# A change to a kernel

A Trainium2 kernel in Tile. Each change is traced through the code before it is run; then its result is given, and at the end why.

## The inputs

From the reference program:

~~~python
D_MODEL = 1024
BATCH = 1
SEQ = 512
DEPTH = 1
CTX_LEN = 256
GRID_W = 64
ATTN_HEADS = 8
ATTN_KV_HEADS = 2
ATTN_GROUP = ATTN_HEADS // ATTN_KV_HEADS
HEAD_DIM = 128
ROPE_AXIS_DIM = HEAD_DIM // 2
ROPE_THETA = 10000.0
Q_BLOCK = 128
GDN_HEADS = 8
GDN_DK = 128
GDN_DV = 128
GDN_CHUNK = 64
SHORT_CONV = 3
D_FF = 2816
FFN_CONV = 3
NORM_EPS = 1e-6
ATTN_Q_W = ATTN_HEADS * HEAD_DIM
ATTN_KV_W = ATTN_KV_HEADS * HEAD_DIM
GDN_QK_W = GDN_HEADS * GDN_DK
GDN_V_W = GDN_HEADS * GDN_DV
GDN_CONV_W = 2 * GDN_QK_W + GDN_V_W
IN_SPLITS = (ATTN_KV_W, ATTN_KV_W, GDN_CONV_W, 2 * GDN_HEADS, 2 * GDN_HEADS, ATTN_Q_W, GDN_V_W, 2 * D_MODEL)
CTX_COLS = 2 * ATTN_KV_W + GDN_CONV_W + 4 * GDN_HEADS
IN_COLS = CTX_COLS + ATTN_Q_W + GDN_V_W + 2 * D_MODEL
kernel_name = 'hybrid_gqa_gdn_convffn_prefix_block'
_drawn_inputs = setup_inputs
def setup_inputs(seed: int = 0) -> dict:
    key = jax.random.key(seed)
    ks = jax.random.split(key, 22)
    f32 = jnp.float32
    def dense(k, shape, fan_in, s=1.0):
        return s * (fan_in ** -0.5) * jax.random.normal(k, shape, f32)
    dt = jnp.exp(jax.random.uniform(ks[10], (DEPTH, 2, GDN_HEADS), f32,
                                    minval=math.log(1e-3), maxval=math.log(1e-1)))
    return {
        'x': jax.random.normal(ks[0], (BATCH, SEQ, D_MODEL), f32),
        'c': jax.random.normal(ks[1], (BATCH, D_MODEL), f32),
        'ctx': jax.random.normal(ks[2], (BATCH, CTX_LEN, D_MODEL), f32),
        'c_ctx': jax.random.normal(ks[3], (D_MODEL,), f32),
        'w_mod': dense(ks[4], (DEPTH, D_MODEL, 6 * D_MODEL), D_MODEL, 0.5),
        'b_mod': 0.02 * jax.random.normal(ks[5], (DEPTH, 6 * D_MODEL), f32),
        'w_in': dense(ks[6], (DEPTH, D_MODEL, IN_COLS), D_MODEL),
        'q_norm_w': 1.0 + 0.05 * jax.random.normal(ks[7], (DEPTH, HEAD_DIM), f32),
        'k_norm_w': 1.0 + 0.05 * jax.random.normal(ks[8], (DEPTH, HEAD_DIM), f32),
        'conv_qkv_w': dense(ks[9], (DEPTH, SHORT_CONV, GDN_CONV_W), SHORT_CONV),
        'a_log': jnp.log(jax.random.uniform(ks[11], (DEPTH, 2, GDN_HEADS), f32, minval=1.0, maxval=16.0)),
        'dt_bias': dt + jnp.log(-jnp.expm1(-dt)),
        'gdn_norm_w': 1.0 + 0.05 * jax.random.normal(ks[12], (DEPTH, GDN_DV), f32),
        'w_pa': dense(ks[13], (DEPTH, ATTN_Q_W, D_MODEL), ATTN_Q_W),
        'w_pd': dense(ks[14], (DEPTH, GDN_V_W, D_MODEL), GDN_V_W),
        'w_out': dense(ks[15], (DEPTH, D_MODEL, D_MODEL), D_MODEL),
        'w_up': dense(ks[16], (DEPTH, D_MODEL, 2 * D_FF), D_MODEL),
        'ffn_conv_w': dense(ks[17], (DEPTH, FFN_CONV, 2 * D_FF), FFN_CONV),
        'ffn_conv_b': 0.02 * jax.random.normal(ks[18], (DEPTH, 2 * D_FF), f32),
        'w_down': dense(ks[19], (DEPTH, D_FF, D_MODEL), D_FF),
        'final_norm_w': 1.0 + 0.05 * jax.random.normal(ks[20], (D_MODEL,), f32),
    }
def setup_inputs(seed=0):
    import zlib
    import numpy as np
    out = dict(_drawn_inputs(seed))
    spreads = {}
    factors = {'ctx': 5.821,
     'c_ctx': 3.131,
     'b_mod': 2.933,
     'q_norm_w': 8.0,
     'k_norm_w': 8.0,
     'gdn_norm_w': 8.0,
     'ffn_conv_b': 8.0}
    for name, (base, spread) in spreads.items():
        noise = np.random.default_rng([zlib.crc32(name.encode()), seed]).standard_normal(out[name].shape)
        drawn = base * np.exp(spread * noise) if base else spread * noise
        out[name] = jnp.asarray(drawn.astype(out[name].dtype))
    for name, factor in factors.items():
        out[name] = (out[name] * factor).astype(out[name].dtype)
    return out
~~~

## The kernel

This version passes the check below. Parts that the changes do not touch are left out, as marked.

~~~python
from contextlib import ExitStack
import concourse.bass as bass
import concourse.tile as tile
from concourse import mybir
F32 = mybir.dt.float32
F32R = mybir.dt.float32r
AF = mybir.ActivationFunctionType
ALU = mybir.AluOpType
AX = mybir.AxisListType
PSUM = bass.MemoryType.PSUM
DRAM = bass.MemoryType.DRAM
P = 128
D = 1024
# ... lines 14 to 17 left out
DFF = 2816
NFF = DFF // P
EPS = 1e-6
HD = 128
NH = 8
NP = 4
BIG = 1e30
NG, NX = 4, 1
NRM = "dve"
SOLVE = 2500000
POPS = (1, 3, 5, 7)
CHUNK, WK, W0, W1, RI, RS, RO = 1, 24, 66, 0, 3.0, 2.8, 2.0
# ... lines 30 to 35 stand in the diff
ORD = 'd4 g0 x0 x1 x2 x3 m0 x4 x5 x6 x7 x8 a1 x9 x10 x11 y0 b1 p0 m1 y1 p1 g2 p2 m2 y2 p3 g3 q4 m3 y3 r4 p5 p6 p7'
RK = 1.0
HB = 2
WS = [1.0, 1.0, 1.0]
WY = [2.0, 2.4, 0.8, 0.8, 1.0, 2.4]
TG = 1
WHB = 3
PMB = 1
XV, YV = 4, 0
NS = 2
MPA, MPD = .25, .14
DA = '203242'
# ... lines 48 to 67 left out
C_ID, C_ONE, C_MS, C_MI, C_TRI = 0, 128, 256, 512, 768
# ... lines 69 to 71 left out
def hybrid_layer_body(tc, x, ctxt, xT, consts, cols, rows, w_mod1, w_mod2, w_av, w_aq, w_cm, w_pa, w_pd, w_out,
                      w_up, w_down, outT, dbg=None):
    nc = tc.nc
    V, A, G, SP = nc.vector, nc.scalar, nc.gpsimd, nc.sync
    pinned = [False]
    class Ordered:
        def matmul(self, *a, **k):
            i = nc.tensor.matmul(*a, **k)
            return tc.keep_in_program_order(i) if pinned[0] else i
        def transpose(self, *a, **k):
            i = nc.tensor.transpose(*a, **k)
            return tc.keep_in_program_order(i) if pinned[0] else i
    T = Ordered()
    class Pairs(list):
        def __getitem__(self, i):
            if not isinstance(i, tuple):
                return list.__getitem__(self, i)
            return list.__getitem__(self, i[1] // 2)[:, i[1] % 2, i[2]]
    es = ExitStack()
# ... lines 91 to 98 stand in the diff
        else:
            (eng or V).tensor_scalar(out=out, in0=a, scalar1=s1, scalar2=s2, op0=op0, op1=op1)
# ... lines 101 to 107 stand in the diff
    def mm3(ps, wh, wl, xh, xl, k, n):
        T.matmul(ps, wh, xh, start=(k == 0), stop=False)
        T.matmul(ps, wh, xl, start=False, stop=False)
        T.matmul(ps, wl, xh, start=False, stop=(k == n - 1))
    def mm(ps, a, b, start=True, stop=True):
        T.matmul(ps, a, b, start=start, stop=stop)
    with es:
        cp = es.enter_context(tc.tile_pool(name="cp", bufs=1))
        dp = es.enter_context(tc.tile_pool(name="dp", bufs=1, space=DRAM))
        ws = es.enter_context(tc.tile_pool(name="ws", bufs=2))
        ps_es = ExitStack()
# ... lines 119 to 128 left out
        cr = es.enter_context(tc.tile_pool(name="cr", bufs=1, side="right"))
        cst = cr.tile([P, C_TRI], F32, name="cst")
        with sooner():
            SP.dma_start(cst[:, 0:C_MS], consts[:, 0:C_MS])
        ident = cst[:, C_ID:C_ID + 128]
        ones = cst[:, C_ONE:C_ONE + 128]
        msk_s = (cst[:, C_MS:C_MS + 128], cst[:, C_MS + 128:C_MS + 256])
# ... lines 136 to 138 left out
        with sooner():
            SP.dma_start(col, cols)
        for o in (8, 32):
            ts(col[:, S_BMOD + o:S_BMOD + o + 8], col[:, S_BMOD + o:S_BMOD + o + 8], 1.0, ALU.add)
        mhalf = cp.tile([P, 32], F32, name="mhalf")
        V.memset(mhalf, -0.5)
        half6 = cpad[:, S_END:S_END + 6]
        G.memset(half6, 0.5)
        epss = {v: cpad[:, S_END + 6 + i:S_END + 7 + i] for i, v in enumerate((1.0, 4.0, 512.0))}
        for v, t in epss.items():
            G.memset(t, v * EPS)
        mod = cr.tile([P, 48], F32, name="mod")
        modc = cp.tile([P, 16], F32, name="modc")
        def rsqrt(out, a, s, eps):
            n = a.shape[1]
            ts(out, a, s, ALU.mult, eps, ALU.add)
            tt(out, out, mhalf[:, 0:n], ALU.pow, G)
# ... lines 156 to 166 left out
        flat = lambda t: t.rearrange("p a b -> p (a b)")
        def load_w(src, nk=KT, pool=None, bufs=OH, n=None):
# ... lines 169 to 172 left out
            with first() if pool is None else ExitStack():
                SP.dma_start(raw[:, 0:n], src)
                act(hi[:, 0:n], raw[:, 0:n])
                tt(lo[:, 0:n], raw[:, 0:n], hi[:, 0:n], ALU.subtract, G if pinned[0] and POOLW else V)
            return hi, lo
        def gemm(ps, w, xh, xl, k0=0, n=KT, tot=KT):
            hi, lo = w
            for k in range(n):
                ks = slice(k * P, k * P + P)
                mm3(ps, hi[:, ks], lo[:, ks], xh[:, k0 + k, :], xl[:, k0 + k, :], k0 + k, tot)
        tdr = [dp.tile([P, NL], F32, name=f"tdr{i}") for i in range(2 * KT)]
        gdr = [dp.tile([P, NL], F32, name=f"gdr{i}") for i in range(NH)]
        gamdr = dp.tile([96, P], F32, name="gamdr")
        kTd = [dp.tile([P, NA], F32, name=f"kTd{i}") for i in range(NH)]
# ... lines 187 to 192 stand in the diff
        gam = cr.tile([P, 96], F32, name="gam")
        ngam = cp.tile([P, 96], F32, name="ngam")
        eg = cp.tile([P, 96], F32, name="eg")
        kdec = cp.tile([P, 96], F32, name="kdec")
        hks = [(cp if i else cr).tile([P, 6], F32, name=f"hk{i}") for i in range(NH)]
        glast = cp.tile([P, 96], F32, name="glast")
        qsc = [cp.tile([P, 8], F32, name=f"qsc{i}") for i in range(4)]
        rkk = [cp.tile([P, 6], F32, name=f"rkk{i}") for i in range(NH)]
        rkq = [cp.tile([P, 4], F32, name=f"rkq{i}") for i in range(NH)]
        hx_es = ExitStack()
        hxp = hx_es.enter_context(tc.tile_pool(name="hxp", bufs=1, side="right"))
        hxH = hxp.tile([P, KT, NL], F32R, name="hxH")
# ... lines 205 to 215 left out
        def gemm_steps(ps, w, xh, xl, n=KT, k0=0, tot=KT):
            hi, lo = w
            ch = chunk[0] * NL // ps.shape[1]
            for k in range(n):
                ks = slice(k * P, k * P + P)
# ... lines 221 to 226 left out
        def conv_taps(t1, tile_idx, ps, o, m):
            cw = col[:, S_CW + 3 * tile_idx:S_CW + 3 * tile_idx + 3]
            with first():
                act(t1[:, o:o + m], ps[:, 0:m], AF.Copy, scale=cw[:, 1:2])
                stt(t1[:, o + 1:o + m], ps[:, 0:m - 1], cw[:, 0:1], t1[:, o + 1:o + m], ALU.mult, ALU.add)
                stt(t1[:, o:o + m - 1], ps[:, 1:m], cw[:, 2:3], t1[:, o:o + m - 1], ALU.mult, ALU.add)
        def conv_silu(out, t1, n):
            with first():
                act(out[:, 0:n], t1[:, 0:n], AF.Tanh, scale=0.5)
                stt(out[:, 0:n], out[:, 0:n], 1.0, t1[:, 0:n], ALU.add, ALU.mult)
# ... lines 237 to 246 left out
        def tokens(h, part, src):
# ... lines 248 to 252 left out
            def piece(c0, m):
                pb = xbank()
                for i in range(m):
                    transpose(pb[:, i, :], src[:, (c0 + i) * P:(c0 + i + 1) * P])
                with first():
                    if part == 1:
                        act(o[:, c0 * P:(c0 + m) * P], flat(pb)[:, 0:m * P])
                    if part != 2:
                        for i in range(m):
                            act(pb[:, i, :], pb[:, i, :], AF.Square, accum_out=kss[:, c0 + i:c0 + i + 1])
                    if part == 2:
                        for i in range(c0, c0 + m):
                            act(o[:, i * P:(i + 1) * P], pb[:, i - c0, :], AF.Copy, scale=hks[h][:, i:i + 1])
            def finish():
                with first():
                    if part != 0:
                        SP.dma_start((None, ktd, vtd)[part][h], o)
                    if part != 2:
                        rr, q = (rkq, rkk)[part][h], (128.0, 1.0)[part]
                        act(rr, kss[:, 0:n], AF.Identity, scale=q, bias=epss[4 * q])
                        tt(rr, rr, mhalf[:, 0:n], ALU.pow, G)
                    if part == 1:
                        act(hks[h], kss[:, 0:n], AF.Identity, scale=0.25, bias=epss[1.0])
                        tt(hks[h], hks[h], half6, ALU.pow, G)
# ... lines 277 to 282 left out
        def defer(fn, age):
            late.append((tick[0] + age, fn))
        def flush(n=99):
            while late and n:
# ... lines 287 to 292 left out
        def head_out(h, part, o):
            if part != 2:
                SP.dma_start((qTd, kTd)[part][h], o[:, 0:(NL if part == 0 else NA)])
            defer(lambda: tokens(h, part, o), (AQ, age[0], age[0])[part])
        def z_proj(h):
            ps = mbank()
            yield from gemm_steps(ps, load_w(w_cm[24 + h]), hxH, hxL)
            with first():
                tz = stp.tile([P, 512], F32, name="tz", tag="t1", bufs=2)
                act(tz, ps, AF.Tanh, scale=0.5)
                o = cbuf()
                stt(o[:, 0:NL], tz, 1.0, ps, ALU.add, ALU.mult)
                SP.dma_start(szd[h], o[:, 0:NL])
        def gate_proj(c, pool=None):
            ps = mbank()
            yield from gemm_steps(ps, load_w(w_cm[32 + c]), hxH, hxL)
            with first():
                o = pool.tile([P, NL], F32, name="go", tag="gt", bufs=2) if pool else cbuf()
                act(o[:, 0:NL], ps, AF.Tanh, scale=0.5)
                SP.dma_start(tdr[c], o[:, 0:NL])
        def late_mods():
            cw = lmp[0].tile([P, D], F32, name="cw")
            ms = lmp[0].tile([P, 32], F32, name="ms")
            def row():
                return lmp[0].tile([P, D], F32, name="wl", tag="wl", bufs=2)
            SP.dma_start(cw, rows[R_C:R_END].partition_broadcast(P))
            th = row()
            act(th, cw, AF.Tanh, scale=0.5)
            stt(cw, th, 1.0, cw, ALU.add, ALU.mult)
            yield
            for j in range(24):
                wl = row()
                SP.dma_start(wl, w_mod2[j])
                tc.keep_in_program_order(V.scalar_tensor_tensor(out=wl, in0=wl, scalar=0.5, in1=cw, op0=ALU.mult, op1=ALU.mult,
                                                                accum_out=ms[:, j:j + 1]))
                if j % 8 == 7:
                    tt(mod[:, 9 + j:17 + j], ms[:, j - 7:j + 1], col[:, S_BMOD + 9 + j:S_BMOD + 17 + j], ALU.add)
                yield
        def gate_mods(pool, fs):
            two_rows = lambda: fs.tile([P, 2, D], F32, name="wl2", tag="ot")
            cw = pool.tile([P, D], F32, name="cw2")
            ms = pool.tile([P, 8], F32, name="ms2")
            SP.dma_start(cw, rows[R_C:R_END].partition_broadcast(P))
            th = two_rows()
            act(th[:, 0], cw, AF.Tanh, scale=0.5)
            stt(cw, th[:, 0], 1.0, cw, ALU.add, ALU.mult)
            yield
            for j in range(0, 8, 2):
                wl = two_rows()
                SP.dma_start(wl, w_mod2[24 + j:26 + j].rearrange("j p d -> p j d"))
                yield
                for i in range(2):
                    tc.keep_in_program_order(V.scalar_tensor_tensor(out=wl[:, i], in0=wl[:, i], scalar=0.5, in1=cw, op0=ALU.mult,
                                                                    op1=ALU.mult, accum_out=ms[:, j + i:j + i + 1]))
                yield
            tt(mod[:, 40:48], ms, col[:, S_BMOD + 40:S_BMOD + 48], ALU.add)
        lm_es, lmp, mods, mcount = ExitStack(), [], late_mods(), [0.0]
        def more_mods(rate):
            mcount[0] += rate
            while mcount[0] >= 1:
                mcount[0] -= 1
                next(mods, None)
# ... lines 355 to 363 left out
        with m1_es:
# ... lines 365 to 368 left out
            def ordered_load(out, in_):
                i = SP.dma_start(out, in_)
                if LPIN:
                    tc.keep_in_program_order(i)
            hw = []
            for op in LORD.split():
                i = int(op[1])
                with sooner():
# ... lines 377 to 383 left out
                    else:
                        xs.append(m1.tile([P, 2, D], F32, name="xs", tag="in", bufs=WB))
# ... lines 386 to 391 left out
            with sooner():
                ordered_load(tabs.rearrange("p a b -> p (a b)"), consts[:, C_COS:C_END])
                ordered_load(wrow, rows[0:512].partition_broadcast(P))
            SP.dma_start(cst[:, C_MS:C_TRI], consts[:, C_MS:C_TRI])
            cs = m1.tile([P, 16], F32, name="cs")
            act(cs, col[:, S_C:S_C + 16], AF.Tanh, scale=0.5)
            stt(cs, cs, 1.0, col[:, S_C:S_C + 16], ALU.add, ALU.mult)
# ... lines 399 to 403 left out
            for i in range(3):
                for t in range(2):
                    act(hxH[:, 6:8, :].rearrange("p a b -> p (a b)"), xs[i][:, t, :], AF.Square, accum_out=ss[:, 2 * i + t:2 * i + t + 1])
                sl = slice(2 * i, 2 * i + 2)
                rsqrt(rs[:, sl], ss[:, sl], 1.0 / D, EPS)
# ... lines 409 to 411 left out
            wsl = lambda k: slice(k * P, k * P + P)
            def gemv(nb, k0=0, k1=KT):
# ... lines 414 to 416 left out
                for k in range(k0, k1):
                    wm, j = wms[2 * nb + k // 4], k % 2
                    if k >= int(FKS[nb]):
                        mm(ps[0:2], cs[:, 2 * k:2 * k + 2], wm[:, k % 4, :], False, k == KT - 1)
                        continue
                    if j == 0:
# ... lines 423 to 425 left out
                        tt(wml, wm[:, k % 4:k % 4 + 2, :], wmh, ALU.subtract, G if k % 4 == 0 and str(nb) in GN else V)
# ... lines 427 to 431 left out
            def mod_cols(nb, mrow):
# ... lines 433 to 435 left out
                ks = slice(2 * nb, 2 * nb + 2)
                p4 = pst.rearrange("p (s k) r -> p s k r", s=2)
                for j, md in enumerate((mod, modc)):
                    tt(m2(md, 0)[:, :, ks], p4[:, :, :, j], m2(col, S_BMOD)[:, :, ks], ALU.add)
                    tt(m2(md, 0)[:, :, ks], p4[:, :, :, 2 + j], m2(md, 0)[:, :, ks], ALU.add)
# ... lines 441 to 443 left out
            def x_cols(j):
# ... lines 445 to 452 left out
                else:
                    V.tensor_copy(dst, pt)
            def modulate(kp):
                for (hh, hl, md, pair), st in zip(sides, stash):
                    n = hh.shape[2]
                    hfs = []
                    for a in range(2):
                        k = 2 * kp + a
                        hf = m1.tile([P, n], F32, name="hf", tag="hf%d" % n, bufs=HB)
                        if n == NL or YV:
                            ts(hf, st[kp][:, a, :], md[:, 8 + k:9 + k], ALU.mult, md[:, k:k + 1], ALU.add,
                               G if YV == 2 and n < NL else V)
                        else:
                            act(hf, st[kp][:, a, :], AF.Identity, scale=md[:, 8 + k:9 + k], bias=md[:, k:k + 1])
# ... lines 467 to 471 left out
            def early_proj(k, heads=slice(0, NS)):
# ... lines 473 to 481 left out
            V.memset(wz.bitcast(F32), 0.0)
# ... lines 483 to 486 left out
            def step(what, i):
# ... lines 488 to 505 left out
                elif what in "qr":
                    early_proj(i, slice(0, 1) if what == "q" else slice(1, NS))
# ... lines 508 to 522 left out
        def decays(g1):
            rowt = g1.tile([P, 32], F32, name="rowt")
            SP.dma_start(rowt, rows[R_A:R_C].partition_broadcast(P))
            trt = g1.tile([P, 2, P], F32, name="trt")
            SP.dma_start(flat(trt), consts[:, C_TRI:C_COS])
# ... lines 528 to 536 left out
            for d in range(2):
                act(v4(beta)[:, d], psc[:, :, d * 8:d * 8 + 8].rearrange("p c h -> p h c"), AF.Tanh, scale=0.5)
                tt(v4(da)[:, d], psc[:, :, 16 + d * 8:24 + d * 8].rearrange("p c h -> p h c"),
                   rowt[:, 16 + d * 8:24 + d * 8].unsqueeze(2).to_broadcast([P, 8, 6]), ALU.add)
            ts(beta, beta, 1.0, ALU.add, 0.5, ALU.mult)
            act(rowt[:, 0:16], rowt[:, 0:16], AF.Exp)
            act(e1, da, AF.Abs)
            act(e1, e1, AF.Exp, scale=-1.0)
            ts(s1, e1, 2.0, ALU.add)
            V.reciprocal(s1, s1)
            tt(s1, s1, e1, ALU.mult)
            tt(s2, s1, s1, ALU.mult)
            ts(pl, s2, 1.0 / 15, ALU.mult)
            for c in (13, 11, 9, 7, 5, 3):
                stt(pl, pl, 1.0 / c, s2, ALU.add, ALU.mult)
            stt(pl, pl, 1.0, s1, ALU.add, ALU.mult)
            ts(pl, pl, 2.0, ALU.mult)
            stt(da, da, 0.0, pl, ALU.max, ALU.add)
            for d in range(2):
                tt(v4(da)[:, d], v4(da)[:, d], rowt[:, d * 8:d * 8 + 8].unsqueeze(2).to_broadcast([P, 8, 6]), ALU.mult)
# ... lines 557 to 564 left out
            V.tensor_copy(gam, pg[:, 0:96])
            ts(ngam, gam, -1.0, ALU.mult)
            act(eg, gam, AF.Exp)
            tt(kdec, pg[:, 128:224], gam, ALU.subtract)
            act(kdec, kdec, AF.Exp)
            act(glast, pg[:, 128:224], AF.Exp)
            yield
            pgt = xbank()[0:96, 0, :]
            T.transpose(pgt, gam, ident)
            gsb = g1.tile([96, P], F32, name="gsb")
            V.tensor_copy(gsb, pgt)
            SP.dma_start(gamdr, gsb)
# ... lines 577 to 586 left out
        with kv_es:
# ... lines 588 to 593 left out
            for (o, ti, r) in ((kA, 0, R_KW), (kB, 1, R_KS), (qA, 0, R_QW), (qB, 1, R_QS)):
                tt(v3(o), v3(tabs[:, ti, :]), wrow[:, r:r + 128].unsqueeze(1).to_broadcast([P, 4, 128]), ALU.mult, G if TG else V)
            def rope(out, src, ta, tb, tmp):
                tt(v3(out), v3(src), ta.unsqueeze(1).to_broadcast([P, 2, 128]), ALU.mult)
                b4 = tb.rearrange("p (a two f) -> p a two f", two=2, f=32)
                for hf in range(2):
                    for h in range(2):
                        s5 = src[:, h * 128:h * 128 + 128].rearrange("p (a two f) -> p a two f", two=2, f=32)
                        o5 = tmp[:, h * 128:h * 128 + 128].rearrange("p (a two f) -> p a two f", two=2, f=32)
                        tt(o5[:, :, hf, :], s5[:, :, 1 - hf, :], b4[:, :, hf, :], ALU.mult)
                tt(out, out, tmp, ALU.add)
            def columns(blk, t, qt, pt=None):
# ... lines 606 to 609 left out
                ts_ = slice(t * P, t * P + P)
                hi, lo = (KH, KL) if blk == 0 else (QH[blk - 2], QL[blk - 2])
                split(hi[:, :, ts_], lo[:, :, ts_], pt)
            pend, dec = [], decays(kvp)
            pinned[0] = KPIN
            psc = next(dec)
            for blk in range(6):
# ... lines 617 to 621 left out
                for t in range(6 if blk < 2 else 4):
# ... lines 623 to 625 left out
                    sl = slice(tk * P, tk * P + P)
                    for k in range(KT):
                        hi, lo = w2[k // wk]
                        wsl = slice((k % wk) * wn, (k % wk) * wn + wn)
# ... lines 630 to 634 left out
                    if (blk, t) in DAT:
                        next(dec, None)
                    if blk == 1:
                        split(VH[:, t, :], VL[:, t, :], pq[:, 0:256])
                        V.tensor_copy(psc[:, t, :], pq[:, 256:288])
                        continue
# ... lines 641 to 666 left out
            for i in range(FQ):
                next(fillA, None)
            pinned[0] = False
        tb_es.close()
        with at_es:
            at2 = at_es.enter_context(tc.tile_pool(name="at2", bufs=1, reuse_waits="tile"))
            aps = at_es.enter_context(tc.tile_pool(name="aps", bufs=1, space=PSUM, reuse_waits="tile"))
            def scores(h, t):
                sl = slice(t * P, t * P + P)
                pS = aps.tile([P, 1024], F32, name="pS", tag="pS")
                for (c0, n) in ((0, 512), (512, 256)):
                    o, kh, kl = pS[:, c0:c0 + n], KH[:, h // 4, c0:c0 + n], KL[:, h // 4, c0:c0 + n]
# ... lines 679 to 685 left out
            def norm(pm, r):
                if NRM == "act":
                    act(pm, pm, AF.Copy, scale=r)
                else:
                    ts(pm, pm, r, ALU.mult, eng=G if NRM == "pool" else V)
            def probs(h, t, pm):
                if t == 0:
                    hold["ao"] = at2.tile([P, NL], F32, name="ao", tag="ao", bufs=2)
                if t % 2 == 0:
                    hold["PH"] = at2.tile([P, 6, 256], F32R, name="PH", tag="PH", bufs=2)
                    hold["PL"] = at2.tile([P, 6, 256], F32R, name="PL", tag="PL", bufs=2)
                ao, PH, PL = hold["ao"], hold["PH"], hold["PL"]
                sl = slice((t % 2) * P, (t % 2) * P + P)
# ... lines 699 to 703 left out
                def values():
                    po = abank()[:, 0:256]
                    vs = slice((h // 4) * 128, (h // 4) * 128 + 128)
# ... lines 707 to 711 left out
                    if t == 3:
                        SP.dma_start(atd[h], ao)
                return values if t % 2 == 1 else None
            def softmax(h, t, pS):
                mx = at2.tile([P, 4], F32, name="mx", tag="mx", bufs=4)
                pm = at2.tile([P, NA], F32, name="pm", tag="pm", bufs=3)
                sc = qsc[h // 2][:, 2 * t + h % 2:2 * t + h % 2 + 1]
                with sooner():
                    V.tensor_reduce(out=mx[:, 0:1], in_=pS[:, 0:NA], axis=AX.X, op=ALU.max)
                    stt(mx[:, 1:2], mx[:, 0:1], -1.0, sc, ALU.mult, ALU.mult)
                    act(pm, pS[:, 0:NA], AF.Exp, scale=sc, bias=mx[:, 1:2], accum_out=mx[:, 2:3])
                with first():
# ... lines 724 to 729 stand in the diff
                pS, pms, pv = scores(0, 0), {}, None
                yield F0
# ... lines 732 to 737 stand in the diff
                    if pend:
                        columns(*pend.pop(0), xbank()[:, 0:2, :])
                    nxt = None
                    if 0 < u <= U:
                        nxt = probs(*at(u - 1), pms.pop(u - 1))
                    yield F2
                    if pv is not None:
                        pv()
                    yield F3
                    pv = nxt
            pinned[0] = PIN
            for n in attend():
                for _ in range(n):
                    next(fillA, None)
            for _ in fillA:
                pass
            chunk[0] = CHUNK
            pinned[0] = False
        ge = ExitStack()
# ... lines 757 to 759 left out
        with early():
# ... lines 761 to 764 left out
            for t in (TTm, Tm):
                G.memset(t, 0.0)
# ... lines 767 to 771 left out
        def gdn_prep(p, eng=G):
            kT = gq.tile([P, 2, NA], F32, name="kT", align_bytes=2048, tag="kT", bufs=2)
            for hh in range(2):
                SP.dma_start(kT[:, hh, :], kTd[2 * p + hh])
            g = gq.tile([P, 32], F32, name="g", tag="g", bufs=2)
            gT = gq.tile([P, 32], F32, name="gT", tag="gT", bufs=2)
            V.memset(g[:, 24:32], 0.0)
            for d in range(2):
                for hh in range(2):
                    r0 = d * 48 + (2 * p + hh) * 6
                    u = slice(12 * d + 6 * hh, 12 * d + 6 * hh + 6)
                    stt(g[:, u], beta[:, r0:r0 + 6], -1.0, rkk[2 * p + hh], ALU.mult, ALU.mult)
                    tt(g[:, u], g[:, u], rkk[2 * p + hh], ALU.mult)
            V.transpose(gT, g)
# ... lines 786 to 791 stand in the diff
                    SP.dma_start(D.rearrange("p a b -> p (a b)"),
                                 gamdr[r0:r0 + 6, :].rearrange("a b -> (a b)").partition_broadcast(P))
                    tt(D, D, msk_s[d].unsqueeze(1).to_broadcast([P, 6, P]), ALU.add, eng)
                    for c in range(6):
                        act(D[:, c, :], D[:, c, :], AF.Exp, scale=-1.0, bias=gam[:, r0 + c:r0 + c + 1])
                tt(NN[:, u, :], NN[:, u, :], Gb, ALU.add, eng)
            return [kT, gT, NN]
        def gdn_solve(pre, eng):
            kT, gT, NN = pre
            for hh in range(2):
                for (c0, n) in ((0, 4), (4, 2)):
                    pb = gks.tile([P, 4, P], F32, name="pk", tag="pk")
                    for i in range(n):
                        sl = slice((c0 + i) * P, (c0 + i + 1) * P)
                        mm(pb[:, i, :], kT[:, hh, sl], kT[:, hh, sl])
                    u = slice(hh * 6 + c0, hh * 6 + c0 + n)
                    with sooner():
                        tt(NN[:, u, :], NN[:, u, :], pb[:, 0:n, :], ALU.mult)
                    yield
            with solver():
                q4 = lambda nm: gq.tile([P, 32, 32], F32, name=nm, align_bytes=2048, tag="q4", bufs=3)
                C = q4("C")
                for b in range(4):
                    sb = slice(32 * b, 32 * b + 32)
                    V.transpose(C[sb, :, 12:24].rearrange("p j u -> p u j"), NN[sb, :, sb])
                    act(C[sb, :, 0:12], NN[sb, :, sb].rearrange("p u j -> p j u"))
                G.memset(C[:, :, 24:32], 0.0)
                X = q4("X")
                V.transpose(flat(X), flat(C))
                tt(X, X, gT.unsqueeze(2).to_broadcast([P, 32, 32]), ALU.mult)
                R = q4("R")
                G.memset(R, 0.0)
                G.memset(flat(R)[:, 0:1024:33], 1.0)
                if True:
                    for j in range(31):
# ... lines 827 to 829 left out
                        tt(pv, X[:, j, j + 1:32].unsqueeze(2).to_broadcast([P, m, n]),
                           R[:, j:j + 1, 0:n].to_broadcast([P, m, n]), ALU.mult, eng)
                        tt(R[:, j + 1:32, 0:n], R[:, j + 1:32, 0:n], pv, ALU.add, eng)
            pre.append(R)
        def gdn_solved(pre, keep, part=None):
            put = tc.keep_in_program_order if keep else lambda i: i
            with solver():
                if part != 1:
                    kT, gT, NN, R = pre
                    put(V.tensor_tensor(out=R, in0=R, in1=gT.unsqueeze(2).to_broadcast([P, 32, 32]), op=ALU.mult))
                if part != 0:
                    R = pre.pop()
                    pre += [gq.tile([P, 32, 32], F32, name=nm, align_bytes=2048, tag="q4", bufs=3) for nm in ("o_tr", "o_nt")]
                    for o, r in zip(pre[3:], (R, R.rearrange("p i k -> p k i"))):
                        put(V.transpose(o.rearrange("p u s -> p s u"), r))
        def gdn_inv(p, pre):
            kT, gT, NN, o_tr, o_nt = pre
            w3 = lambda t, c: flat(t)[:, 0:384].rearrange("p (u c) -> p u c", c=c)
            q = lambda a: slice(32 * a, 32 * a + 32)
            AB = ((0, 0, 1), (1, 1, 0), (0, 2, 3), (1, 3, 2))
            TOP = ((0, 1), (3, 2))
            HV = ((slice(0, 64), slice(64, 128)), (slice(64, 128), slice(0, 64)))
            us = (slice(0, 12), slice(12, 24))
            TT, TN = (o_tr, o_nt), (o_nt, o_tr)
            pys = [w3(pbank(), 32) for _ in AB]
            for u in range(12):
                for (d, a, b), py in zip(AB, pys):
                    mm(py[q(a), u, :], NN[q(b), u, q(a)], TT[d][q(b), 12 * d + u, :])
            with sooner():
                for i, ((d, a, b), py) in enumerate(zip(AB, pys)):
                    (V.tensor_copy if i % 2 else act)(Y1[q(a)], py[q(a)])
                for d, b in ((0, 2), (0, 3), (1, 0), (1, 1), (0, 0), (0, 1), (1, 2), (1, 3)):
                    G.tensor_copy(TTm[q(b), d, :, q(b)], TT[d][q(b), us[d], :])
# ... lines 863 to 869 left out
            with sooner():
                for (d, e, f), pz in zip(AB, pzs):
                    (act if e % 2 else V.tensor_copy)(TTm[q(e), d, :, q(f)], pz[q(e)])
                for d in range(2):
                    a, b = TOP[d]
                    V.transpose(Tm[q(b), :, 32 * (a % 2):32 * (a % 2) + 32], TTm[q(a), d, :, q(b)])
            yield WY[1]
            for hh in range(2):
                pys = [w3(pbank(), 64) for _ in range(2)]
                for u in range(6):
                    for d in range(2):
                        sA, sB = HV[d]
                        mm(pys[d][sA, u, :], NN[sB, hh * 6 + u, sA], TTm[sB, d, hh * 6 + u, sB])
                with sooner():
                    for d in range(2):
                        sA, sB = HV[d]
                        (V.tensor_copy if d else act)(Y2[hh][sA], pys[d][sA])
# ... lines 887 to 898 left out
        def gdn_load(p):
# ... lines 900 to 902 left out
            for hh in range(2):
                h = 2 * p + hh
                SP.dma_start(flat(vtok[:, 6 * hh:6 * hh + 6, :]), vtd[h])
                SP.dma_start(flat(ktok[:, 6 * hh:6 * hh + 6, :]), ktd[h])
                SP.dma_start(qT[:, hh, :], qTd[h])
            return qT, ktok, vtok
        def gdn_scan(p, pre, seqs, nxt):
# ... lines 910 to 915 left out
            def decay_mask(c):
                M2 = gpool[0].tile([P, 2, 2, P], F32, name="M2", tag="M2", bufs=4)
                for d in range(2):
                    for hh in range(2):
                        SP.dma_start(M2[:, d, hh, :], gamdr[cidx(d, hh, c), :].partition_broadcast(P))
                    tt(M2[:, d], M2[:, d], msk_i[d].unsqueeze(1).to_broadcast([P, 2, P]), ALU.add, G)
                    for hh in range(2):
                        kc = cidx(d, hh, c)
                        act(M2[:, d, hh, :], M2[:, d, hh, :], AF.Exp, bias=ngam[:, kc:kc + 1])
                return M2
            def intra(c):
                M2 = masks[c]
# ... lines 928 to 930 left out
                for d in range(2):
                    tt(M2[:, d], pb[:, 0:2, :], M2[:, d], ALU.mult)
                return M2
            masks = {c: decay_mask(c) for c in (4, 3, 5, 2)}
            PTs = {}
            for st in range(6):
# ... lines 937 to 948 left out
                for d in range(2):
                    c = seq[d][st]
                    if S[d] is not None:
                        r = gpool[0].tile([P, 2, P], F32, name="r", tag="r", bufs=2)
                        for hh in range(2):
                            u = hh * 6 + c
                            kc = cidx(d, hh, c)
                            stt(r[:, hh, :], pks[d][:, hh, :], eg[:, kc:kc + 1], vtok[:, u, :], ALU.mult, ALU.subtract)
# ... lines 957 to 965 left out
                for d in range(2):
                    c = seq[d][st]
                    if st < 5:
                        dk = gpool[0].tile([P, 2, P], F32, name="dk", tag="dk", bufs=2)
                        for hh in range(2):
                            kc = cidx(d, hh, c)
                            act(dk[:, hh, :], pds[d][:, hh, :], AF.Copy,
                                scale=kdec[:, kc:kc + 1])
                    if lat:
                        dl = gpool[0].tile([P, 2, P], F32, name="dl", tag="dl", bufs=6)
                        V.tensor_copy(dl, pds[d][:, 0:2, :])
# ... lines 977 to 979 left out
                    if st < 5:
# ... lines 981 to 986 left out
                        else:
                            for hh in range(2):
                                kc = cidx(d, hh, c)
                                stt(Sn[:, hh, :], S[d][:, hh, :], glast[:, kc:kc + 1], pu[:, hh, :], ALU.mult, ALU.add)
                    if lat:
# ... lines 992 to 994 left out
                        for hh in range(2):
                            kc = cidx(d, hh, c)
                            if st < 4:
                                act(oacc[:, hh, c - 2, :], pq[:, hh, :], AF.Copy, scale=eg[:, kc:kc + 1])
                            else:
                                stt(oacc[:, hh, c - 2, :], pq[:, hh, :], eg[:, kc:kc + 1], oacc[:, hh, c - 2, :], ALU.mult, ALU.add)
# ... lines 1001 to 1006 left out
                if st >= 4:
                    for d in range(2):
# ... lines 1009 to 1014 left out
                        tt(oacc[:, :, c - 2, :], oacc[:, :, c - 2, :], pe[:, 0:2, :], ALU.add)
            hold[p] = oacc
        def gdn_out(p):
# ... lines 1018 to 1023 left out
            for hh in range(2):
                tt(f[:, 4 * hh:4 * hh + 4], rqh(p, hh), rqh(p, hh), ALU.mult)
            tt(f, f, oss, ALU.mult)
            rsqrt(f, f, 1.0 / HD, EPS)
            for hh in range(2):
                tt(f[:, 4 * hh:4 * hh + 4], f[:, 4 * hh:4 * hh + 4], rqh(p, hh), ALU.mult)
# ... lines 1030 to 1032 left out
            for hh in range(2):
                sz = gpool[0].tile([P, NL], F32, name="sz", tag="sz", bufs=2)
                SP.dma_start(sz, szd[2 * p + hh])
# ... lines 1036 to 1038 left out
                stt(sz, flat(pb), gwh, sz, ALU.mult, ALU.mult)
                if p < 2:
                    SP.dma_start(gdr[2 * p + hh], sz)
# ... lines 1042 to 1045 left out
        def gsplit(h):
            if h % 2 == 0:
                if h < 4:
                    ts_ = [gq.tile([P, 32, 32], F32R, name="g_s", align_bytes=2048, tag="q4", bufs=3) for _ in range(2 if h == 0 else 1)]
                    if h == 2:
                        ts_.append(gq.tile([P, 12, P], F32R, name="g_n", align_bytes=2048, tag="NN", bufs=2))
                elif h == 4:
                    ts_ = [gq.tile([P, 12, P], F32R, name="g_n", align_bytes=2048, tag="NN", bufs=2),
# ... lines 1054 to 1058 left out
                ts_ = [flat(t) for t in ts_]
# ... lines 1060 to 1063 left out
        def gdn_reload():
            yield from gdn_out(2)
            for h in range(4):
                sz = gpool[0].tile([P, NL], F32, name="sz", tag="sz", bufs=2)
                SP.dma_start(sz, gdr[h])
# ... lines 1069 to 1073 left out
        with early():
            pre = gdn_prep(0, V if P0 else G)
        pas_es, y_es, yt = ExitStack(), ExitStack(), []
        gpool, ready = [], []
        def filler():
# ... lines 1079 to 1088 left out
            while late:
# ... lines 1090 to 1094 left out
            def load_at(pool, h0):
# ... lines 1096 to 1100 left out
                for i in range(4):
                    gt = atA.tile([P, NL], F32, name="gt", tag="gt", bufs=2)
                    SP.dma_start(gt, atd[h0 + i])
# ... lines 1104 to 1110 left out
            next(mods)
            atB = pas_es.enter_context(tc.tile_pool(name="atB", bufs=1, side="right", reuse_waits="tile"))
            load_at(atB, 4)
            def finish_pa(c, pa):
                ga = atA.tile([P, 512], F32, name="ga", tag="gt", bufs=2)
                SP.dma_start(ga, tdr[c])
                stt(ga, ga, 1.0, pa, ALU.add, ALU.mult)
                SP.dma_start(tdr[c], ga)
# ... lines 1119 to 1126 left out
            def finish_pd(c, pd):
                yH, yL = yt
                gd = yp.tile([P, 512], F32, name="gd", tag="gd", bufs=2)
                SP.dma_start(gd, tdr[KT + c])
                ga = yp.tile([P, 512], F32, name="ga", tag="ga", bufs=2)
                SP.dma_start(ga, tdr[c])
                stt(gd, gd, 1.0, pd, ALU.add, ALU.mult)
                tt(gd, gd, ga, ALU.add, G)
                act(yH[:, c, :], gd, AF.Copy, scale=0.5)
# ... lines 1136 to 1141 left out
        def head_steps(ps, w, xs, h):
            ks = slice(h * P, h * P + P)
            mm3(ps, w[0][:, ks], w[1][:, ks], xs[h][0], xs[h][1], h, NH)
        def head_gemm(ps, w, xs, rate):
            for h in range(NH):
                while xs[h] is None:
# ... lines 1148 to 1151 left out
        def paired(w, c, xs, finish, rate):
            two = [(mbank(), load_w(w[c + i])) for i in range(2)]
            for h in range(NH):
                while xs[h] is None:
# ... lines 1156 to 1164 left out
        def weave(g, rate):
            for w in g:
                count[0] += rate * (w or 1)
                while count[0] >= 1.0:
                    count[0] -= 1.0
                    next(fill, None)
        def both(a, b):
            for w in a:
                next(b, None)
# ... lines 1174 to 1181 left out
        weave(gdn_solve(pre, G if 0 in SPOOL else V), RK)
        gdn_solved(pre, False)
        weave(wait(W0), 1.0)
        def stage(p, pre, nxt):
            inv = gdn_inv(p, pre)
            if nxt is not None:
                yield from both(inv, gdn_solve(nxt, G if p + 1 in SPOOL else V))
            else:
                yield from inv
        for p in range(NP):
# ... lines 1192 to 1195 left out
            while not gpool or len(ready) < 2 * p + 2:
                next(fill)
# ... lines 1198 to 1202 left out
        next(last)
# ... lines 1204 to 1212 left out
        for c in range(KT):
            SP.dma_start(x1[c], xT[:, c, :])
        with ExitStack() as fe:
            fs = fe.enter_context(tc.tile_pool(name="fs", bufs=1, reuse_waits="tile"))
            HT = NL // 2
            half = lambda i: slice(i * HT, i * HT + HT)
# ... lines 1219 to 1221 left out
            def add_sq(c, i):
                sq = fs.tile([P, HT], F32, name="sq", tag="sq", bufs=2)
                act(sq, x1[c][:, half(i)], AF.Square)
                if c == 0:
                    V.tensor_copy(acc[i], sq)
                elif c < KT - 1:
                    tt(acc[i], acc[i], sq, ALU.add)
# ... lines 1229 to 1376 left out
def _layout(i):
# ... lines 1378 to 1408 left out
    qw, kw = np.asarray(i["q_norm_w"])[0], np.asarray(i["k_norm_w"])[0]
# ... lines 1410 to 1444 left out
~~~

## The check

Each version is built for the chip and then run in the instruction-level simulator with its race detector on. The run must end, and the outputs must be finite and agree with the reference within bounds. A version can fail by a data race, a semaphore race, a deadlock, NaN or inf, wrong values, a read of memory that it has not written, or a refusal by the build. The simulator fills memory that was never written with NaN and refuses most reads of bytes that still belong to an earlier tile. Tile gives a tile its slot at its first write; tiles of one tag take their slots in the order in which the code first writes them, while other ready work may be reordered; a deadlock over slots is found when the kernel is built.

## Change 1, to the kernel above

~~~diff
--- before.py
+++ after.py
@@ -30,6 +30,7 @@
 RI0 = 2.4
 NB = 6 - NX
 POOLW = 0
+ND, DN = 4, 2
 KV = 10
 GN = ''
 FKS = '4466'
@@ -91,8 +92,15 @@
     def dump(name, ap):
         if dbg is not None and name in dbg:
             SP.dma_start(dbg[name], ap)
+    strict = [False]
+    def put(i):
+        return tc.keep_in_program_order(i) if strict[0] else i
+    def in_order(fn, *a):
+        strict[0] = True
+        fn(*a)
+        strict[0] = False
     def tt(out, a, b, op, eng=None):
-        (eng or V).tensor_tensor(out=out, in0=a, in1=b, op=op)
+        put((eng or V).tensor_tensor(out=out, in0=a, in1=b, op=op))
     def ts(out, a, s1, op0, s2=None, op1=None, eng=None):
         if op1 is None:
             (eng or V).tensor_scalar(out=out, in0=a, scalar1=s1, scalar2=None, op0=op0)
@@ -101,7 +109,7 @@
     def stt(out, a, s, b, op0, op1):
         V.scalar_tensor_tensor(out=out, in0=a, scalar=s, in1=b, op0=op0, op1=op1)
     def act(out, a, f=AF.Copy, **kw):
-        A.activation(out, a, f, **kw)
+        put(A.activation(out, a, f, **kw))
     def split(hi, lo, src):
         act(hi, src)
         tt(lo, src, hi, ALU.subtract)
@@ -187,6 +195,7 @@
         qTd = [dp.tile([P, NL], F32, name=f"qTd{i}") for i in range(NH)]
         ktd = [dp.tile([P, NA], F32, name=f"ktd{i}") for i in range(NH)]
         vtd = [dp.tile([P, NA], F32, name=f"vtd{i}") for i in range(NH)]
+        nnd = [dp.tile([P, 6 * P], F32, name=f"nnd{i}") for i in range(ND)]
         szd = [dp.tile([P, NL], F32, name=f"szd{i}") for i in range(NH)]
         atd = [dp.tile([P, NL], F32, name=f"atd{i}") for i in range(NH)]
         beta = cr.tile([P, 96], F32, name="beta")
@@ -724,6 +733,37 @@
                     V.reciprocal(mx[:, 3:4], mx[:, 2:3])
                     norm(pm, mx[:, 3:4])
                 return pm
+            def decays():
+                NN = at2.tile([P, 6, P], F32, name="NN0")
+                Gb = at2.tile([P, 6, P], F32, name="Gb0")
+                rows6 = lambda d, h: slice(d * 48 + h * 6, d * 48 + h * 6 + 6)
+                def masks(D, d, h):
+                    SP.dma_start(D.rearrange("p a b -> p (a b)"),
+                                 gamdr[rows6(d, h), :].rearrange("a b -> (a b)").partition_broadcast(P))
+                    tt(D, D, msk_s[d].unsqueeze(1).to_broadcast([P, 6, P]), ALU.add, G)
+                def decay(D, d, h, c0):
+                    for c in range(c0, c0 + DN):
+                        kc = rows6(d, h).start + c
+                        act(D[:, c, :], D[:, c, :], AF.Exp, scale=-1.0, bias=gam[:, kc:kc + 1])
+                def merge(h):
+                    tt(NN, NN, Gb, ALU.add, G)
+                    SP.dma_start(nnd[h], NN.rearrange("p a b -> p (a b)"))
+                for h in range(ND):
+                    yield 0, lambda: masks(NN, 0, h)
+                    yield 1, lambda: masks(Gb, 1, h)
+                    yield 1, lambda: None
+                    for D, d in ((NN, 0), (Gb, 1)):
+                        for c in range(0, 6, DN):
+                            yield 1, lambda: decay(D, d, h, c)
+                    yield 0, lambda: merge(h)
+            pieces, left = decays(), [0.0]
+            def decay_pieces():
+                left[0] += 1
+                while left[0] > 0:
+                    share, fn = next(pieces, (99, None))
+                    left[0] -= share
+                    if fn:
+                        in_order(fn)
             def attend():
                 U = 4 * NH
                 at = lambda u: (u // 4, u % 4)
@@ -732,6 +772,7 @@
                 for u in range(U + 2):
                     if u < U:
                         pms[u] = softmax(*at(u), pS)
+                        decay_pieces()
                     if u + 1 < U:
                         pS = scores(*at(u + 1))
                     yield F1
@@ -786,6 +827,9 @@
             NN = gq.tile([P, 12, P], F32, name="NN", align_bytes=2048, tag="NN", bufs=2)
             for hh in range(2):
                 u = slice(6 * hh, 6 * hh + 6)
+                if 2 * p + hh < ND:
+                    SP.dma_start(flat(NN[:, u, :]), nnd[2 * p + hh])
+                    continue
                 Gb = gq.tile([P, 6, P], F32, name="Gb", tag="Gb", bufs=1)
                 for d, D in ((0, NN[:, u, :]), (1, Gb)):
                     r0 = d * 48 + p * 12 + hh * 6
~~~

### Trace

1. The diff, hunk by hunk.
 - Constants: `ND, DN = 4, 2`.
 - Helpers: `strict`, `put`, `in_order`; `tt` and `act` now pass their instruction through `put`.
 - DRAM: four tiles `nnd[i]`, [128, 768] fp32, in `dp` (bufs=1, own names).
 - Attention block: a generator `decays()` with SBUF tiles `NN0` and `Gb0` ([128, 6, 128] fp32, 3072 bytes per partition each) in `at2`; `pieces`, `left`, `decay_pieces`.
 - `attend`: one call `decay_pieces()` after each `softmax`, under `if u < U`.
 - `gdn_prep`: for `2 * p + hh < ND`, NN's half is loaded from `nnd[2 * p + hh]` and the old computation is skipped by `continue`.

2. Helpers. With `strict[0]` False, `put` returns the instruction unchanged, so all other `tt` and `act` calls keep their meaning. `gdn_solved` binds its own local `put = tc.keep_in_program_order if keep else ...`, a local of that nested function, so it does not replace the one that `tt` closes over. `in_order` sets and clears the flag around a plain call, and no piece yields inside it. This closes.

3. Name `decays`. Is the older `def decays(g1)` lost? A `with` block makes no scope, so the new `def decays():` rebinds the same name. The old one is used at `pend, dec = [], decays(kvp)`, which executes earlier, in `with kv_es`; `dec` is by then a generator object with its own body. `pieces, left = decays(), [0.0]` comes after the new def. This closes by execution order.

4. Late binding in the lambdas. `lambda: masks(NN, 0, h)` and `lambda: decay(D, d, h, c)` read `h`, `D`, `d`, `c` when called. `decay_pieces` calls `in_order(fn)` before the next `next(pieces, ...)`, so the generator still stands at that yield and the variables hold the intended values. `D` is a local of the generator, so the module's `D = 1024` is untouched. This closes.

5. Values of one piece against the removed computation. Old row start: `r0 = d * 48 + p * 12 + hh * 6`. New: `d * 48 + h * 6` with h = 2p + hh. For p=1, hh=1, d=1: 48+12+6 = 66, and 48+18 = 66. `decay` covers c0 and c0+1 for c0 = 0, 2, 4, so all six chunks, with the same `scale=-1.0` and the bias column r0 + c. `merge` adds the two directions and stores. The content agrees with the old path.

6. Operands. The `tt(..., G)` calls in `masks` and `merge` touch SBUF only (`NN0`, `Gb0`, `msk_s`). The Trainium skill states that GpSimd cannot access PSUM; none is involved here. The activations take SBUF input and a [128, 1] bias from `gam`. The DMAs run between DRAM and SBUF on `SP`: `NN.rearrange("p a b -> p (a b)")` is [128, 768], as is `nnd[h]`, and `flat(NN[:, u, :])` in `gdn_prep` is also 768 wide. Shapes fit.

7. Reuse of `NN0` between heads. For h=1, `masks(NN, 0, 1)` overwrites the buffer that `merge(0)`'s DMA reads. Could the load pass the store? Both go on SP, and the skill says that placing two DMAs on one queue does not order them. Tile tracks the write after read on the tile itself and emits the semaphore wait, so this closes. The `Gb0` overwrite is likewise tracked against the Pool add in `merge(0)`.

8. Pinning. Pinned activations and Pool adds wait on the mask DMAs, whose only source is `gamdr` and whose targets are the previous head's buffers, all written earlier in program order. The printed pieces need nothing traced later, so no cycle appears. The remaining `dec` steps that write `gamdr` lie partly in left-out lines; the old `gdn_prep` also needed them, but later in the program. That point cannot be settled from print.

9. Does every piece run? Shares per head in yield order: masks NN 0, masks Gb 1, empty 1, six decays of 1 each, merge 0. The sum is 8 per head. `decay_pieces` adds 1 and loops `while left[0] > 0`.
 - Call 1 (u=0): left 1; masks(NN,0,0), left 1; masks(Gb,1,0), left 0; stop.
 - Call 2: left 1; empty piece, left 0.
 - Calls 3 to 8: one decay each; after call 8 left is 0, so the loop stops before the merge.
 - Call 9 (u=8): left 1; merge(0) with share 0, left 1; masks(NN,0,1), left 1; masks(Gb,1,1), left 0.
 So head h starts in call 8h+1, and merge(h) runs in call 8h+9.

10. The middle and last trips. merge(1) falls in call 17 and merge(2) in call 25. Call 25 also starts head 3, call 26 is empty, and calls 27 to 32 do its six decays. merge(3) would need call 33. How many calls are there? `U = 4 * NH` = 32, and the call stands under `if u < U`, so u = 0..31 gives 32 calls. The trips u=32 and u=33 do not call it. Call 32 ends with left 0 on the last decay.

11. Is there a drain elsewhere? After `for n in attend()` come `for _ in fillA: pass`, `chunk[0] = CHUNK` and `pinned[0] = False`; no line there advances `pieces`. The diff adds only one call to `decay_pieces`, and since both names are new, no left-out unchanged line can use them. So merge(3) never runs. Its statement `SP.dma_start(nnd[h], ...)` is the only writer of `nnd[3]`.

12. The reader. `gdn_prep` with p=1, hh=1: 2*1+1 = 3 < 4, so `SP.dma_start(flat(NN[:, u, :]), nnd[2 * p + hh])` reads `nnd[3]`, followed by `continue`. The main loop runs `NP = 4` pairs, and pair 1 needs its NN from this function. The source is a DRAM tile with no write anywhere. On every schedule this is a read of memory never written; if it were let through, NaN would enter NN, then the solve and the outputs.

13. Remaining places. `nnd[0]` to `nnd[2]` are written in calls 9, 17 and 25, before `gdn_prep(0)` is traced, and Tile tracks DRAM tiles of `dp`, so those reads are ordered. The growth of 6 KiB in `at2` cannot be summed, since that stage's other tiles are partly left out.

14. Weighing. The missing merge(3) is certain and independent of schedule. It should show first as the read of unwritten `nnd[3]`; NaN in the outputs is the second form, if such a DRAM read is not stopped at once, and a build refusal of an unwritten tile is a smaller one. The forecast is a failure by reading unwritten memory.

Verdict before the run: it reads memory that it has not written, or goes out of bounds (chance of passing: 4 in 100).

### Result

The version produced NaN or inf.

~~~text
NonfiniteError: nnd3_146 has 98304 nan elements, 100%
~~~

## Trying a fix

Steps 10 to 12 found this fault: `nnd3_146` is the tile of `nnd[3]`, and its 98304 NaN elements are all of 128 by 768, the store that `merge(3)` never makes. A repair must supply call 33; the loop already has trips 32 and 33.

~~~diff
--- before.py
+++ after.py
@@ -773,5 +773,5 @@
                     if u < U:
                         pms[u] = softmax(*at(u), pS)
-                        decay_pieces()
+                    decay_pieces()
                     if u + 1 < U:
                         pS = scores(*at(u + 1))
~~~

Calls 1 to 32 stay as they were. Call 33, at u=32, runs `merge(3)` while `h` is still 3, then takes (99, None) and leaves -98; call 34 only raises that to -97. So `nnd[3]` is written before pair 1 is prepared, and `at2` is still open. The patch adds no tile. The risk left is a second fault behind the NaN, in pair 1 or later, but the build and the earlier reads already went through. Chance of passing: 90 in 100.

The patched version passed the check.

The run confirms that the late call emits the store of head 3 and that the check meets no second fault behind it; the patched version was not run on a chip. The patch cures the fault and gives up nothing of the change. "A repair must supply call 33" is too strong: a loop over `pieces` after `for _ in fillA`, or a smaller share in `decays`, would also emit `merge(3)`.

## Why change 1 failed

The deciding rule comes from the code: a generator runs only as far as it is advanced, so a store that stands in its last piece exists only if some call reaches that piece. Before the change `gdn_prep` built both halves of `NN` itself, in straight-line code, and relied on no count of `decay_pieces` calls. A chip would be harmed too, since its program also lacks the store and the half of `NN` that belongs to head 3 would take whatever bytes lay there.

The trace in hindsight. The verdict was right that the version fails and that `nnd[3]` is never written, but it named a read of unwritten memory where the check reported NaN. Steps 9 to 11 decided it; their counts stand on recount. Step 12 is right that nothing writes `nnd[3]`, and the message names the DRAM tile and its elements, so the tile stood in the built program. Step 14 expected first "the read of unwritten `nnd[3]`" and second NaN in the outputs; the report was NaN in the tile `nnd3_146` itself. Step 13 left the space in `at2` open and step 8 the pinning, both resting on left-out lines. The message comes from a built program, so the build accepted both there, and the patched version ran to its end with the same `NN0`, `Gb0` and pinned helpers.

To carry over. When work is cut into generator pieces paid for by shares per call, add up the shares of all pieces before the last storing one. With one unit per call and `while left[0] > 0`, the number of calls must be greater than that sum; here both are 32, so the last piece is one call short although its own share is 0. Also look for a drain after the loop.
